# A change to a kernel

A Trainium2 kernel in raw Bass. Each change is traced through the code before it is run; then its result is given, and at the end why.

## The inputs

From the reference program:

~~~python
D_MODEL = 1024
BATCH = 1
SEQ = 256
DEPTH = 1
MEM_LEN = 256
RMS_EPS = 1e-6
NEG_INF = -1e30
FORCE = 1e6
POOL_WINDOWS = (2, 4, 8, 16)
POOL_GROUPS = len(POOL_WINDOWS)
POOL_GROUP_DIM = D_MODEL // 8
POOL_WIDTH = POOL_GROUPS * POOL_GROUP_DIM
NSA_HEADS = 16
NSA_KV_HEADS = 4
NSA_GROUP = NSA_HEADS // NSA_KV_HEADS
HEAD_DIM = 64
NSA_WIDTH = NSA_HEADS * HEAD_DIM
KV_WIDTH = NSA_KV_HEADS * HEAD_DIM
CMP_LEN = 32
CMP_STRIDE = 16
SEL_BLOCK = 64
N_SELECT = 16
WINDOW = 512
NSA_Q_BLOCK = 64
X_HEADS = 4
X_HEAD_DIM = 128
X_WIDTH = X_HEADS * X_HEAD_DIM
N_BUCKETS = 32
MAX_DISTANCE = 128
PEER_HEADS = 8
N_KEYS = 128
N_EXPERTS = N_KEYS * N_KEYS
PEER_QDIM = 256
PEER_HALF = PEER_QDIM // 2
PEER_TOPK = 16
PEER_TOKEN_BLOCK = 128
N_BRANCHES = 3
IN_WIDTHS = (POOL_WIDTH, NSA_WIDTH, 6 * KV_WIDTH, 3 * NSA_HEADS, X_WIDTH, N_BRANCHES * D_MODEL)
IN_SPLITS = tuple(int(s) for s in np.cumsum(IN_WIDTHS)[:-1])
D_IN = int(sum(IN_WIDTHS))
DEPTH_2 = 2
CHUNK = 64
Q_BLOCK = 128
def setup_inputs(seed=0):
    out = dict(first_inputs(seed))
    for name, value in second_inputs(seed + 1).items():
        if name != "x":
            out[name + "_2"] = value
    return out
def setup_inputs(seed=0):
    import zlib
    import numpy as np
    out = dict(_drawn_inputs(seed))
    spreads = {}
    factors = {'pe_k': 64.0,
     'g_mem': 8.0,
     'g_ffn': 5.171,
     'mix_norm_2': 2.75,
     'mla_q_norm_2': 8.0,
     'mla_kv_norm_2': 4.76,
     'ple_norm_2': 21.655}
    for name, (base, spread) in spreads.items():
        noise = np.random.default_rng([zlib.crc32(name.encode()), seed]).standard_normal(out[name].shape)
        drawn = base * np.exp(spread * noise) if base else spread * noise
        out[name] = __import__('jax').numpy.asarray(drawn.astype(out[name].dtype))
    for name, factor in factors.items():
        out[name] = (out[name] * factor).astype(out[name].dtype)
    return out
~~~

## The kernel

This version passes the check below. Parts that the changes do not touch are left out, as marked.

~~~python
import math
from contextlib import ExitStack
import concourse.bass as bass
from concourse import mybir
ALU = mybir.AluOpType
ACT = mybir.ActivationFunctionType
F32 = mybir.dt.float32
U32 = mybir.dt.uint32
F32R = mybir.dt.float32r
I32 = mybir.dt.int32
AX_X = mybir.AxisListType.X
P = 128
T = 256
TT = T // P
D = 1024
DC = D // P
POOL_W, NSA_W, KV_W = 512, 1024, 256
NSA_HEADS, NSA_GROUPS, HEAD = 16, 4, 64
HEADS_PER_GROUP = NSA_HEADS // NSA_GROUPS
CMP_LEN, CMP_STRIDE = 32, 16
N_CMP = (T - CMP_LEN) // CMP_STRIDE + 1
CMP_SLOT = 32
LP = CMP_LEN // 2
# ... lines 24 to 29 left out
MLA_HEADS, ROPE = 8, 64
FOX_HEADS = 8
# ... lines 32 to 46 left out
RING = 4
PANEL = FC * P
GATHERS = 8
LAG = 3
# ... lines 51 to 55 left out
        self.first = 0
# ... lines 57 to 68 left out
def panels_of(eng, job, body, ahead=0, peeled=0):
    for j in range(peeled):
        body(Step(job.first, j, 0, False))
    turns = (job.panels - peeled - ahead) // RING
    done = peeled
    if turns >= 2 and job.first >= RING:
        with eng.Fori(0, turns) as i:
            for j in range(peeled, peeled + RING):
                body(Step(job.first, j, i, True))
        done += turns * RING
    for j in range(done, job.panels):
        body(Step(job.first, j, 0, False))
def over_partitions(row, n):
    return bass.AP(row.tensor, row.offset, [[0, n], [1, row.shape[-1]]])
def build(nc, a, out, onehot, inv_freq):
    ctx = ExitStack()
    with ctx:
        def sb(name, shape, dt=F32):
            return ctx.enter_context(nc.sbuf_tensor(name, shape, dt))
        sems = {}
        def sem(name):
            if name not in sems:
                sems[name] = ctx.enter_context(nc.semaphore(name))
            return sems[name]
        xT = sb("xT", [P, DC, T])
# ... lines 94 to 99 left out
        squares = work[:, :, :, :].rearrange("p n a b -> p (n a b)")
        ident = sb("ident", [P, P])
        ones = sb("ones", [P, P])
# ... lines 103 to 128 left out
        merge = part(24 * T).rearrange("p (c t) -> p c t", c=24)
# ... lines 130 to 216 left out
        p_in = part(4 * 256).rearrange("p (i t d) -> p i t d", i=2, t=2)
# ... lines 218 to 220 left out
        fbias = part(8)
        freq = part(1)
        posi = part(256)
# ... lines 224 to 245 left out
        bank = [ctx.enter_context(nc.psum_tensor(f"bank{i}", [P, 512], F32)) for i in range(RING)]
        psS = [ctx.enter_context(nc.psum_tensor(f"psS{i}", [P, 512], F32)) for i in range(2)]
        psP = ctx.enter_context(nc.psum_tensor("psP", [P, 512], F32))
        psO = ctx.enter_context(nc.psum_tensor("psO", [P, 512], F32))
        toeplitz = nc.dram_tensor("toeplitz", (NSA_HEADS, P, 384), F32, kind="Internal")
        w_in = a["w_in"][0]
        L = range(2)
# ... lines 253 to 299 left out
        for j_ in jobs:
            if j_.name in FIRST_BLOCK:
                j_.split = lambda j, parts=FIRST_BLOCK[j_.name]: parts
            if j_.name in ("mla_o", "fq", "fk", "fv", "ff", "fox_o"):
# ... lines 304 to 313 left out
        landed = [sem(f"landed{k}") for k in range(RING)]
        multiplied = sem("multiplied")
        emptied = [sem(f"emptied{k}") for k in range(RING)]
        high = sem("high")
        low = sem("low")
        def after(st, n):
# ... lines 320 to 329 stand in the diff
            return low, split_no(job_, st) + 1 - sooner
        def high_of(job_, st):
            n = job_.rows(st.j) * job_.width
            if job_.name.startswith("ple"):
                lo = 2048 * (st.j % 2)
                return w_high[:, (job_.split_first + st.j // 2) % 2, lo:lo + n], n, (1, 2, 2)[st.j] if st.j < 3 else 3
            w = w_high1 if job_.name in FIRST_BLOCK else w_high
            return w[:, (job_.split_first + st.j) % 2, 0:n], n, 1
        in_parts = [(j_, k) for j_ in jobs if j_.split for k in range(j_.panels)]
        def first_part(key, s, make):
            if key in ("mla", "fox") and s in (4, 6) or key == "x" and s < 2:
                jb = by_name["merge" if key == "x" else key + "_o"]
                make(jb, Step(jb.first, s if key == "x" else (s - 4) // 2, 0, False))
        def two_on(job_, st):
            if st.per or st.j + 2 < job_.panels:
                return job_, after(st, 2)
            n = job_.split_first + st.j + 2
            if n >= len(in_parts) or (in_parts[n][0].name in ("ffn_in00", "mla_o", "fox_o") and job_ is not in_parts[n][0]):
# ... lines 348 to 377 left out
        for key, us in (("nsa", nsa_units), ("x", x_units), ("mla", mla_units), ("fox", fox_units)):
# ... lines 379 to 383 left out
        class Channel:
            def __init__(self, name, depth):
                self.full, self.free, self.depth = sem(name + "_full"), sem(name + "_free"), depth
                self.put = self.got = 0
            def claim(self, pe):
                if self.put >= self.depth:
                    pe.wait_ge(self.free, self.put - self.depth + 1)
                self.put += 1
                return (self.put - 1) % self.depth
            def take(self, eng):
                self.got += 1
                eng.wait_ge(self.full, self.got)
                return (self.got - 1) % self.depth
        turned_back = []
        chS, chP, chO = Channel("S", 2), Channel("P", 1), Channel("O", 1)
        norms = {}
        def norm(name, src, dst, gain, chunks, after_job=None):
# ... lines 401 to 403 left out
            if chunks == DC:
                whole[name] = len(whole)
        early, whole = {}, {}
        norm("mix", xT, nT, ("g_mix", 0), DC)
        norm("mem", memT, memT, ("g_mem", 0), DC)
        norm("peer", xT, nT, ("g_ffn", 0), DC, "w_o")
        norm("first", xT, xT, ("g_final", 0), DC)
        norm("ffn00", xT, nT, ("ffn_norm_2", 0), DC, "first")
        norm("mix0", xT, nT, ("mix_norm_2", 0), DC, "ffn_out00")
        norm("cq", cqT, cqT, ("mla_q_norm_2", 0), 2)
        norm("ckv", ckvT, ckvT, ("mla_kv_norm_2", 0), 1)
        norm("ffn01", xT, nT, ("ffn_norm_2", 8), DC, "mla_o")
        norm("ple0", xT, nT, ("ple_norm_2", 0), DC, "ffn_out01")
        norm("ffn10", xT, nT, ("ffn_norm_2", 16), DC, "ple0")
        norm("mix1", xT, nT, ("mix_norm_2", 8), DC, "ffn_out10")
        norm("ffn11", xT, nT, ("ffn_norm_2", 24), DC, "fox_o")
# ... lines 420 to 425 stand in the diff
        early_sum = sem("early_sum")
        squared_v, squared_s = sem("squared_v"), sem("squared_s")
        rooted, normed = sem("rooted"), sem("normed")
        src_ready = sem("src_ready")
# ... lines 430 to 432 left out
        def _(sp):
            for jb in jobs:
                def load(st):
                    if not (isinstance(st.number, int) and st.number < RING):
# ... lines 437 to 448 left out
        def _(pool):
# ... lines 450 to 480 left out
            def early_squares(name):
                n = norms[name][0]
                e, after_job, width = early[name]
                total, one = squares[:, 0:width * T], squares[:, 512:512 + width * T]
                pool.wait_ge(normed, n)
                for g in range(DC // width - 1):
# ... lines 487 to 490 left out
                    else:
                        no = by_name[after_job].first + g
                        pool.wait_ge(emptied[no % RING], no // RING + 1)
# ... lines 494 to 500 left out
            def first_lows(name):
                jb = by_name[name]
                for j in range(2):
                    st = Step(jb.first, j, 0, False)
                    wh, n, _ = high_of(jb, st)
                    pool.wait_ge(high, split_no(jb, st) + 1)
                    pool.tensor_tensor(w_low[:, st.slot, 0:n], ring[:, st.slot, 0:n], wh.bitcast(F32), ALU.subtract)\
                        .then_inc(sem("pool_low"), 1)
# ... lines 509 to 516 left out
            for t in range(TT):
                for ph, rows in enumerate(("peer_u", "peer_v")):
# ... lines 519 to 523 left out
                    with pool.Fori(0, PEER_HEADS) as h:
                        pool.wait_ge(sem("ids_ready"), h + (t * PEER_HEADS + 1))
                        for row in range(TOPK):
                            k = row % GATHERS
                            if (t, ph) == (0, 1) and k in BY_PE:
                                n_pe = (row // GATHERS) * len(BY_PE) + BY_PE.index(k)
# ... lines 530 to 533 left out
                                             numbers[:, t, bass.ds(h * TOPK + row, 1)]).then_inc(sem("idcol_ready"), 1)
                            pool.wait_ge(sem("idcol_ready"), h * TOPK + (n + row + 1))
                            pool.sem_inc(sem("gather_turn"), 1)
                            pool.indirect_dma_start(
# ... lines 538 to 543 stand in the diff
                if name != "peer":
                    early_squares(name)
        @block.scalar
        def _(act):
# ... lines 548 to 567 left out
                return act.activation(dst, src, ACT.Copy)
            def from_P(dst, cols=slice(0, 512), rows=slice(0, P), name="turned"):
                chP.take(act)
# ... lines 571 to 581 stand in the diff
                chP.take(act)
                if n > 0:
                    act.wait_ge(normed, n)
                act.activation(root[:, :], psP[:, 0:T], ACT.Sqrt, scale=1.0 / (P * c), bias=eps[:, 0:1]).then_inc(rooted, 1)
                act.wait_ge(rooted, n + 1)
                act.sem_inc(chP.free, 1)
            def empties(name, body):
                jb = by_name[name]
                def one(st):
# ... lines 591 to 596 left out
                panels_of(act, jb, one, ahead=2 if jb.split else 0)
# ... lines 598 to 610 left out
            def first_high(name):
                for j in range(2):
                    high_part(by_name[name], Step(by_name[name].first, j, 0, False))
            def attention(key):
                base, us = unit_base[key]
                n = len(us)
                for s in range(n + 2):
                    first_part(key, s, high_part)
                    if s >= 2:
                        gu, w = base + s - 2, us[s - 2]["width"]
                        if gu >= LAG:
                            act.wait_ge(chO.full, gu - LAG + 1)
                        chP.take(act)
                        copy_out(probT[:, gu % LAG, 0:w], psP[:, 0:w]).then_inc(chP.free, 1)
                        act.wait_ge(chP.free, chP.got)
# ... lines 626 to 635 left out
            def input_T(dst):
                for t in range(TT):
                    for h in range(2):
                        chP.take(act)
                        copy_out(dst[:, 4 * h:4 * h + 4, t * P:(t + 1) * P], quads(psP[:, :])).then_inc(chP.free, 1)
                act.wait_ge(chP.free, chP.got)
# ... lines 642 to 646 left out
            act.wait_ge(chP.free, chP.got)
# ... lines 648 to 651 left out
            copy_out(table[0:NSA_HEADS, 0:T], psP[0:NSA_HEADS, 0:T]).then_inc(chP.free, 1)
            act.wait_ge(chP.free, chP.got)
# ... lines 654 to 699 left out
            copy_out(vc, psP[:, 0:HEAD]).then_inc(chP.free, 1)
            act.wait_ge(chP.free, chP.got)
# ... lines 702 to 704 left out
            for t in range(TT):
                chP.take(act)
                copy_out(pcmpT[:, t], quads(psP[:, :])).then_inc(chP.free, 1)
            act.wait_ge(chP.free, chP.got)
# ... lines 709 to 714 left out
            def turn_back(dst, quarters, high_too=None):
                for t in range(TT):
                    for h in range(quarters):
# ... lines 718 to 721 left out
                        copy_out(dst[:, 4 * h:4 * h + 4, t * P:(t + 1) * P], quads(psP[:, :])).then_inc(chP.free, 1)
                act.wait_ge(chP.free, chP.got)
# ... lines 724 to 731 left out
            for j in range(4):
                high_ahead(by_name["nsa_out"], Step(by_name["nsa_out"].first, j, 0, False))
                act.wait_ge(sem("merged"), j + 1)
                copy_out(n_high2[:, 2 * j:2 * j + 2, :], merge[:, 2 * j:2 * j + 2, :]).then_inc(sem("m_high"), 1)
            high_of_each("w_o")
            norm_root("peer")
            for j in range(PEER_HEADS):
# ... lines 739 to 742 left out
                if j == 1:
                    for q in range(4):
                        chP.take(act)
                        copy_out(subT[:, 4 * q:4 * q + 4, :], quads(psP[:, :])).then_inc(chP.free, 1)
                    act.wait_ge(chP.free, chP.got)
                    act.sem_inc(sem("sub_T"), 1)
                if j == 2:
                    for t in range(TT):
                        for h in range(2):
                            chP.take(act)
                            copy_out(hrow[:, t, 512 * h:512 * h + 512], psP[:, :]).then_inc(chP.free, 1)
                    act.wait_ge(chP.free, chP.got)
                    act.sem_inc(sem("hrow_T"), 1)
            for t in range(TT):
# ... lines 757 to 760 left out
                if t == 0:
                    act.wait_ge(sem("weights"), 1)
                    with act.Fori(0, SLOTS // GATHERS) as i:
                        for n, k in enumerate(BY_PE):
                            act.wait_ge(sem("pe_rows"), i * len(BY_PE) + (n + 1))
                            act.sem_inc(sem("act_turn"), 1)
                            copy_out(wcol[:, n:n + 1], wgt[:, 0, bass.ds(i * GATHERS + k, 1)]).then_inc(sem("wcol_ready"), 1)
# ... lines 768 to 780 stand in the diff
                    act.wait_ge(norm_pair, PAIRS * whole[name] + q + 1)
                    copy_out(n_high[:, 2 * q:2 * q + 2, :], nT[:, 2 * q:2 * q + 2, :]).then_inc(sem("n_high"), 1)
            def ffn_gates(i, s_):
                jb, jo = by_name[f"ffn_in{i}{s_}"], by_name[f"ffn_out{i}{s_}"]
# ... lines 785 to 789 left out
                def one(st):
# ... lines 791 to 804 left out
                        at_ = st.at(lambda j: 2 * (j // 2))
                        dst = h_high[:, bass.ds(at_, 2), :] if st.per else h_high[:, at_:at_ + 2, :]
                        copy_out(dst, sgate[:, (st.j // 2 + k0) % 2, :].rearrange("p (c t) -> p c t", c=2))\
                            .then_inc(sem("h_high"), 1)
# ... lines 809 to 817 stand in the diff
            act.activation(cosT[0:ROPE, :], ang[0:ROPE, 0, :], ACT.Sin, scale=0.5).then_inc(sem("sines"), 1)
            act.activation(sinT[0:ROPE, :], ang[0:ROPE, 0, :], ACT.Sin).then_inc(sem("sines"), 1)
            norm_root("cq")
            norm_root("ckv")
# ... lines 822 to 826 left out
            def uq_out(st, bk):
# ... lines 828 to 830 left out
                copy_out(rope_in[0:ROPE, :], bk[0:ROPE, T:2 * T])
# ... lines 832 to 842 left out
            for i in L:
                chP.take(act)
                copy_out(pT[:, i].rearrange("p c t -> p (c t)"), psP[:, :]).then_inc(chP.free, 1)
            act.wait_ge(chP.free, chP.got)
# ... lines 847 to 855 left out
            def ple_gates(name):
# ... lines 857 to 859 left out
                def one(st):
# ... lines 861 to 896 left out
            for t in range(TT):
                for h in range(2):
                    chP.take(act)
                    copy_out(xrow[:, t, 512 * h:512 * h + 512], psP[:, :]).then_inc(sem("out_rows"), 1)
# ... lines 901 to 903 left out
        def _(pe):
            def products(name, ready=None, only=None, pairs_ready=None):
# ... lines 906 to 908 left out
                def one(st):
# ... lines 910 to 940 left out
                    for n_, (dst, ops) in enumerate(groups):
                        for k in range(c):
                            if pairs_ready and st.j == 0 and n_ == 0 and k % 2 == 0:
                                pe.wait_ge(pairs_ready[0], pairs_ready[1] + k // 2 + 1)
                            for i_, (wt, act_) in enumerate(passes):
                                lhs, rhs = ops(wt, act_, k)
# ... lines 947 to 953 stand in the diff
            def all_left(name):
                last = by_name[name].first + by_name[name].panels
                for k in range(RING):
                    pe.wait_ge(emptied[k], (last - 1 - k) // RING + 1)
            def turn(pieces):
                chP.claim(pe)
                for o, src in pieces:
                    n, m = src.shape[0], src.shape[1]
                    mm = pe.transpose(psP[0:m, o:o + n], src, ident[0:n, 0:n])
                mm.then_inc(chP.full, 1)
            def norm_sum(name):
# ... lines 965 to 971 stand in the diff
                else:
                    e, after_job, width = early[name]
                    pe.wait_ge(early_sum, e + 1)
                    chP.claim(pe)
                    for k in range(width):
                        pe.matmul(psP[:, 0:T], ones[:, :], squares[:, k * T:(k + 1) * T], start=(k == 0), stop=False)
                    pe.wait_ge(squared_v, n + 1)
                    for k in range(width):
                        mm = pe.matmul(psP[:, 0:T], ones[:, :], squares[:, 1024 + k * T:1024 + (k + 1) * T], start=False,
                                       stop=(k == width - 1))
                mm.then_inc(chP.full, 1)
            def attention(key):
                base, us = unit_base[key]
                n = len(us)
                for s in range(n + LAG):
                    if s < n:
                        u = us[s]
                        ps = psS[chS.claim(pe)]
                        half = u["width"] - T
                        for t, (lo, hi) in enumerate(((0, half), (half, u["width"]))):
                            for k, (ql, kr) in enumerate(zip(u["lhs"], u["rhs"])):
                                mm = pe.matmul(ps[:, lo:hi], ql[:, t * P:(t + 1) * P], kr[:, 0:hi - lo],
                                               start=(k == 0), stop=(k == len(u["lhs"]) - 1))
                        mm.then_inc(chS.full, 1)
# ... lines 996 to 999 left out
                    if s >= LAG:
# ... lines 1001 to 1004 left out
                        for t, pieces in SEGS[u["width"]]:
                            for k, (c, kt) in enumerate(pieces):
                                mm = pe.matmul(psO[:, lo + t * dv:lo + (t + 1) * dv], probT[:, gu % LAG, c * P:(c + 1) * P],
                                               u["v"][kt], start=(k == 0), stop=(k == len(pieces) - 1))
                        mm.then_inc(chO.full, 1)
# ... lines 1010 to 1025 left out
            pe.matmul(psP[0:NSA_HEADS, 0:T], rel[0:BUCKETS, :], hot[0:BUCKETS, :], start=True, stop=True).then_inc(chP.full, 1)
# ... lines 1027 to 1038 left out
            for l in range(LP):
                mm = pe.matmul(psP[0:HEAD, 0:4 * N_CMP], w_cmp[:, 0, l, :], blkk[:, l, :, 0:N_CMP], start=(l == 0), stop=(l == LP - 1))
            mm.then_inc(chP.full, 1)
            chP.claim(pe)
            for l in range(LP):
                mm = pe.matmul(psP[:, 0:HEAD], blkv[:, l].rearrange("p g c -> p (g c)"), w_cmp[:, 1, l, :],
                               start=(l == 0), stop=(l == LP - 1))
            mm.then_inc(chP.full, 1)
            pe.wait_ge(sem("kc_ready"), 1)
            all_left("vx")
            for par in range(2):
                ps = psS[chS.claim(pe)]
                lo = HEAD * par
                for t in range(TT):
                    for g in (par, par + 2):
                        for r in range(HEADS_PER_GROUP):
                            o = (t * NSA_HEADS + g * HEADS_PER_GROUP + r) * 16
                            mm = pe.matmul(ps[:, o:o + N_CMP], qT[lo:lo + HEAD, (g // 2) * 4 + r, t * P:(t + 1) * P],
                                           kcT[lo:lo + HEAD, g // 2, :], start=True, stop=True)
                mm.then_inc(chS.full, 1)
# ... lines 1059 to 1062 left out
            for g in range(NSA_GROUPS):
                ps = psS[chS.claim(pe)]
                lo = CMP_SLOT * g
                for t in range(TT):
                    for r in range(HEADS_PER_GROUP):
                        o = t * T + r * HEAD
                        mm = pe.matmul(ps[:, o:o + HEAD], pcmpT[lo:lo + N_CMP, t, r, :], vc[lo:lo + N_CMP, :],
                                       start=True, stop=True)
                mm.then_inc(chS.full, 1)
            pe.wait_ge(sem("pooled"), 1)
            pe.wait_ge(sem("grp_in"), 16)
            for half in range(2):
                ps = psS[chS.claim(pe)]
                for g in (2 * half, 2 * half + 1):
                    mm = pe.matmul(ps[:, (g % 2) * T:(g % 2 + 1) * T], w_grp[:, g, :], uT[:, g, :], start=True, stop=True)
                mm.then_inc(chS.full, 1)
# ... lines 1079 to 1083 left out
            products("merge", (sem("merge_low"), PAIRS))
# ... lines 1085 to 1091 left out
            def key_scores(t, pair):
                ps = psS[chS.claim(pe)]
                for j in range(4):
                    c = 4 * pair + j
                    mm = pe.matmul(ps[:, j * P:(j + 1) * P], qpT[:, c, t * P:(t + 1) * P], subT[:, c, :], start=True, stop=True)
                mm.then_inc(chS.full, 1)
            def queries_left(pair):
                for n in (q_first + 2 * pair, q_first + 2 * pair + 1):
                    pe.wait_ge(emptied[n % RING], n // RING + 1)
# ... lines 1101 to 1120 left out
            def row_sum(lhs, rhs, start, stop):
                for q in range(2):
                    mm = pe.matmul(bank[q][:, :], lhs, rhs[:, 512 * q:512 * q + 512] if rhs.shape[-1] > 512 else rhs,
                                   start=start, stop=stop)
                return mm
# ... lines 1126 to 1137 left out
            for t in range(TT):
                pe.wait_ge(sem("experts_done"), t + 1)
                for q in range(2):
                    ps = psS[chS.claim(pe)]
# ... lines 1142 to 1148 stand in the diff
                products(f"ffn_in{i}{s}", pairs_ready=(sem("n_low"), PAIRS * split_norms.index(n)))
                products(f"ffn_out{i}{s}", pairs_ready=(sem("h_low"), (2 * i + s) * (FC // 2)))
            ffn(0, 0)
            norm_sum("mix0")
            products("cq", pairs_ready=(norm_pair, PAIRS * whole["mix0"]))
            products("ckv")
            norm_sum("cq")
            norm_sum("ckv")
            products("uq", (normed, norms["cq"][0] + 1))
            products("ukv", (normed, norms["ckv"][0] + 1))
            all_left("ukv")
            pe.wait_ge(sem("rope_go"), 2 + MLA_HEADS)
            pe.wait_ge(sem("p_in"), 32)
            for i in L:
                turn([(c * T + t * P, p_in[:, i, t, c * P:(c + 1) * P]) for c in range(2) for t in range(TT)])
# ... lines 1164 to 1166 left out
            products("mla_o", (sem("o_low"), 10))
# ... lines 1168 to 1170 left out
            products("ple0", pairs_ready=(sem("n_low"), PAIRS * split_norms.index("ple0")))
            ffn(1, 0)
            norm_sum("mix1")
            products("fq", pairs_ready=(sem("n_low"), PAIRS * split_norms.index("mix1")))
# ... lines 1175 to 1179 left out
            for t in range(TT):
                for j in range(t + 1):
                    mm = pe.matmul(ps[:, t * FOX_HEADS:(t + 1) * FOX_HEADS], tri[:, j, t * P:(t + 1) * P], logf[:, j, :],
                                   start=(j == 0), stop=(j == t))
            mm.then_inc(chS.full, 1)
            pe.wait_ge(sem("forget"), 4)
            for h2 in range(FOX_HEADS // 2):
                ps = psS[chS.claim(pe)]
                for j in range(2):
                    h = 2 * h2 + j
                    for t in range(TT):
                        mm = pe.matmul(ps[:, j * T:(j + 1) * T], logf_wide[:, t, h * P:(h + 1) * P], tri[:, t, :],
                                       start=(t == 0), stop=(t == TT - 1))
                mm.then_inc(chS.full, 1)
# ... lines 1194 to 1197 left out
            products("fox_o", (sem("o_low"), 14))
            ffn(1, 1)
            norm_sum("ple1")
            products("ple1", pairs_ready=(sem("n_low"), PAIRS * split_norms.index("ple1")))
            norm_sum("final")
            pe.wait_ge(normed, norms["final"][0] + 1)
            for t in range(TT):
                for q in range(2):
                    turn([(j * P, xT[:, 4 * q + j, t * P:(t + 1) * P]) for j in range(4)])
        @block.vector
        def _(dve):
# ... lines 1209 to 1213 left out
            def tt(o, x, y, op):
                return dve.tensor_tensor(o, x, y, op)
# ... lines 1216 to 1218 left out
                return dve.scalar_tensor_tensor(out=o, in0=x, scalar=s, in1=y, op0=op0, op1=op1)
            def ready(name):
                dve.sem_inc(src_ready, 1)
# ... lines 1222 to 1228 stand in the diff
                    width = early[name][2]
                    x_ = src[:, c - width:c, :]
                    tt(squares[:, 1024:1024 + width * T].rearrange("p (c t) -> p c t", c=width), x_, x_, ALU.mult)\
                        .then_inc(squared_v, 1)
# ... lines 1233 to 1236 left out
                def low_half(q):
# ... lines 1238 to 1240 left out
                    tt(n_low[:, h_, :], nT[:, h_, :], n_high[:, h_, :].bitcast(F32), ALU.subtract).then_inc(sem("n_low"), 1)
                for k in range(c):
                    ins = stt(dst[:, k, :], src[:, k, :], gains[:, g + k:g + k + 1], rstd[:, :], ALU.mult, ALU.mult)
                    if name == "first" and k < c - 1:
                        ins.then_inc(sem("first_chunk"), 1)
                    elif c == DC and k % 2 and k < c - 1:
# ... lines 1247 to 1249 left out
                ins.then_inc(normed, 1)
                dve.wait_ge(normed, n + 1)
                if c == DC:
                    dve.sem_inc(norm_pair, PAIRS if name == "first" else 1)
# ... lines 1254 to 1256 left out
            def low_part(jb, st):
                wh, n, _ = high_of(jb, st)
                dve.wait_ge(high, split_no(jb, st) + 1)
                tt(w_low[:, st.slot, 0:n], ring[:, st.slot, 0:n], wh.bitcast(F32), ALU.subtract).then_inc(low, 1)
# ... lines 1261 to 1264 left out
            def first_low(name):
                for j in range(2):
                    low_part(by_name[name], Step(by_name[name].first, j, 0, False))
            def low_after(name):
                low_ahead(by_name[name], Step(by_name[name].first, by_name[name].panels - 1, 0, False))
            def o_low(n, high, whole=nT, low_=n_low):
                for t in range(TT):
                    for h in range(whole.shape[1] // 4):
# ... lines 1273 to 1275 left out
                        tt(low_[x_], whole[x_], high[x_].bitcast(F32), ALU.subtract).then_inc(sem("o_low"), 1)
            def empties(name, body):
                jb = by_name[name]
                def one(st):
# ... lines 1280 to 1284 left out
            def settle(name):
                last = by_name[name].first + by_name[name].panels
                for k in range(RING):
                    dve.wait_ge(emptied[k], (last - 1 - k) // RING + 1)
            def halves(ap):
                return ap.rearrange("p (c t) -> p c t", c=2)
            def attention(key):
                base, us = unit_base[key]
                n = len(us)
                for s in range(n + LAG):
# ... lines 1295 to 1303 left out
                    if s < n:
# ... lines 1305 to 1307 left out
                        stt(soft[:, sl, 0:w], ps[:, 0:w], v["scale"], v["mask"][:, 0:w], ALU.mult, ALU.add).then_inc(chS.free, 1)
                        dve.wait_ge(chS.free, chS.got)
# ... lines 1310 to 1330 left out
                dve.wait_ge(chO.free, chO.got)
# ... lines 1332 to 1351 left out
            dve.wait_ge(emptied[(last.first) % RING], last.first // RING + 1)
            dve.wait_ge(emptied[(last.first + 1) % RING], (last.first + 1) // RING + 1)
# ... lines 1354 to 1371 left out
            for par in range(2):
# ... lines 1373 to 1375 left out
                tt(mine(scmp, N_CMP), mine(ps[:, :].rearrange("p (n c) -> p n c", c=16), N_CMP), mine(bcmp, N_CMP),
                   ALU.add).then_inc(chS.free, 1)
            dve.wait_ge(chS.free, chS.got)
# ... lines 1379 to 1381 left out
            tt(scmp, scmp, over_c(cstat[:, 0]), ALU.subtract).then_inc(sem("cmp_scores"), 1)
# ... lines 1383 to 1388 left out
            dve.wait_ge(emptied[g_last % RING], g_last // RING + 1)
# ... lines 1390 to 1397 left out
            for g in range(NSA_GROUPS):
                ps = psS[chS.take(dve)]
                dve.tensor_copy(o_nsa[:, :, 256 * g:256 * g + 256], halves(ps[:, :])).then_inc(chS.free, 1)
            for half in range(2):
# ... lines 1402 to 1405 left out
                ins.then_inc(chS.free, 1)
            dve.wait_ge(chS.free, chS.got)
# ... lines 1408 to 1420 left out
            for k in range(RING):
                dve.wait_ge(emptied[k], (m_last - k) // RING + 1)
# ... lines 1423 to 1426 left out
            tt(merge[:, 0:8, :], merge[:, 0:8, :], merge[:, 16:24, :], ALU.add).then_inc(sem("two_merged"), 1)
            dve.wait_ge(sem("two_merged"), 1)
            low_after("x_out")
            def m_part(j):
                dve.wait_ge(sem("m_high"), j + 1)
                h_ = slice(2 * j, 2 * j + 2)
                tt(m_low[:, h_, :], merge[:, h_, :], n_high2[:, h_, :].bitcast(F32), ALU.subtract).then_inc(sem("m_low"), 1)
            for j in range(4):
# ... lines 1435 to 1441 left out
                tt(merge[:, h_, :], merge[:, h_, :], merge[:, 8 + 2 * j:10 + 2 * j, :], ALU.add).then_inc(sem("merged"), 1)
# ... lines 1443 to 1456 left out
            def choose(t, h):
# ... lines 1458 to 1470 left out
                if h % 2:
                    dve.sem_inc(chS.free, 1)
# ... lines 1473 to 1502 left out
            def gates_of(t):
                g3 = gate[:, t].rearrange("p (h k) -> p h k", h=8)
                b0 = best[:, :, 0:1]
                top_b = bass.AP(b0.tensor, b0.offset, [list(b0.ap[0]), [16, 8], [0, 16]])
                tt(g3, best, top_b, ALU.subtract).then_inc(sem("best_ready"), 1)
                dve.wait_ge(sem("gate_exp"), t + 1)
                link(dve.tensor_reduce(gsum, g3, AX_X, ALU.add))
                link(dve.reciprocal(gsum, gsum))
                gs_b = bass.AP(gsum.tensor, gsum.offset, [list(gsum.ap[0]), [1, 8], [0, 16]])
                link(tt(g3, g3, gs_b, ALU.mult))
# ... lines 1513 to 1531 left out
            def sum_rows(t, lo, rounds, others=()):
                before = (2 * t + 1) * ROUNDS + lo
                with dve.Fori(0, rounds) as i:
                    for k in range(GATHERS):
# ... lines 1536 to 1539 left out
                        stt(yacc[:, t, :], gath[:, k, :], wgt[:, t, bass.ds(i * GATHERS + (lo * GATHERS + k), 1)], yacc[:, t, :],
                            ALU.mult, ALU.add).then_inc(sem("rows_used"), 1)
# ... lines 1542 to 1546 left out
            for t in range(TT):
                if t == 0:
                    for h in range(PEER_HEADS):
                        dot_head(t, h)
                        if h + AHEAD < PEER_HEADS:
                            choose(t, h + AHEAD)
                    dve.wait_ge(sem("rows_used"), SLOTS + GATHERS)
                else:
                    dot_rows(t, 0, ROUNDS)
                dve.sem_inc(sem("dots_ready"), 1)
                if t == 0:
                    gates_of(0)
                dve.wait_ge(sem("gelu_done"), t + 1)
                link(tt(wgt[:, t], wgt[:, t], gate[:, t], ALU.mult))
                dve.sem_inc(sem("weights"), 1)
                link(dve.memset(yacc[:, t], 0.0))
                if t == 0:
                    for h in range(PEER_HEADS):
                        choose(1, h)
                        sum_rows(t, h * PER_HEAD, PER_HEAD, BY_PE)
                    gates_of(1)
                    dve.wait_ge(sem("pe_sum"), 1)
                    for q in range(2):
                        y_ = yacc[:, t, 512 * q:512 * q + 512]
                        link(tt(y_, bank[q][:, :], y_, ALU.add))
# ... lines 1572 to 1583 stand in the diff
                jb, jo = by_name[f"ffn_in{i}{s}"], by_name[f"ffn_out{i}{s}"]
                k0 = pairs_done[0]
                pairs_done[0] += FC // 2
# ... lines 1587 to 1589 left out
                def one(st):
# ... lines 1591 to 1593 left out
                    gate_slot = (st.slot - 1) % RING
                    g_uses = (jb.first + st.j - 1) // RING + 1
# ... lines 1596 to 1599 left out
                    tt(sg, halves(bank[st.slot][:, :]), sg, ALU.mult).then_inc(emptied[st.slot], 1)
# ... lines 1601 to 1606 left out
                    tt(h_low[:, both, :], sg, h_high[:, both, :].bitcast(F32), ALU.subtract).then_inc(sem("h_low"), 1)
# ... lines 1608 to 1610 left out
                for j in range(DC):
# ... lines 1612 to 1615 left out
                    stt(xT[:, j, :], bank[st.slot][:, 0:T], 0.5, xT[:, j, :], ALU.mult, ALU.add).then_inc(emptied[st.slot], 1)
                settle(f"ffn_out{i}{s}")
            def ple(i):
# ... lines 1619 to 1621 left out
                def one(st):
# ... lines 1623 to 1626 left out
                    gate_slot = (st.slot - 1) % RING
                    g_uses = (by_name[name].first + st.j - 1) // RING + 1
# ... lines 1629 to 1633 left out
                    x_ = xT[:, bass.ds(at_, 2), :] if st.per else xT[:, at_:at_ + 2, :]
                    sg = halves(sgate[:, (st.j // 2 + k0) % 2, :])
                    tt(sg, halves(bank[st.slot][:, :]), sg, ALU.mult).then_inc(emptied[st.slot], 1)
                    dve.wait_ge(emptied[st.slot], st.uses + 1)
                    if st.per:
                        dve.sem_inc(sem("dve_turn"), 1)
                    tt(x_, x_, sg, ALU.add).then_inc(sem("sgate_free"), 1)
# ... lines 1641 to 1647 stand in the diff
            dve.wait_ge(sem("pos_in"), 48)
            R = slice(0, ROPE)
            link(dve.tensor_copy(posf[R, :], posi[R, :].bitcast(I32)))
            link(ts(ang[R, 0], posf[R, :], freq[R, 0:1], ALU.mult))
            link(ts(ang[R, 1], ang[R, 0], INV_TWO_PI, ALU.mult))
            link(ts(ang[R, 1], ang[R, 1], MAGIC, ALU.add))
            link(ts(ang[R, 1], ang[R, 1], -MAGIC, ALU.add))
            for part_ in TWO_PI_PARTS:
                link(stt(ang[R, 0], ang[R, 1], -part_, ang[R, 0], ALU.mult, ALU.add))
# ... lines 1657 to 1659 left out
            link(tt(cosT[R, :], cosT[R, :], cosT[R, :], ALU.mult))
            ts(cosT[R, :], cosT[R, :], -2.0, ALU.mult, 1.0, ALU.add)
            link(ts(sinT[0:32, :], sinT[0:32, :], -1.0, ALU.mult))
# ... lines 1663 to 1687 left out
            for i in L:
                dve.wait_ge(sem("p_high"), i + 1)
                tt(p_low[:, i], pT[:, i], p_high[:, i].bitcast(F32), ALU.subtract).then_inc(sem("p_low"), 1)
# ... lines 1691 to 1730 left out
            dve.tensor_copy(cumq, ps[:, 0:16].rearrange("p (t h) -> p t h", t=TT)).then_inc(chS.free, 1)
            for h2 in range(FOX_HEADS // 2):
                ps = psS[chS.take(dve)]
                ts(ncum[:, 2 * h2:2 * h2 + 2, P:3 * P], halves(ps[:, :]), -1.0, ALU.mult)
                ts(ncum[:, 2 * h2:2 * h2 + 2, 0:P], halves(ps[:, :])[:, :, 0:P], -1.0, ALU.mult).then_inc(chS.free, 1)
            dve.wait_ge(chS.free, chS.got)
# ... lines 1737 to 1753 left out
def kernel(**inputs):
# ... lines 1755 to 1762 left out
    freq = np.concatenate([half, half])[:, None]
# ... lines 1764 to 1776 left out
~~~

## The check

Each version is built for the chip and then run in the instruction-level simulator with its race detector on. The run must end, and the outputs must be finite and agree with the reference within bounds. A version can fail by a data race, a semaphore race, a deadlock, NaN or inf, wrong values, a read of memory that it has not written, or a refusal by the build. The simulator fills memory that was never written with NaN and refuses most reads of bytes that still belong to an earlier tile.

## Change 1, to the kernel above

~~~diff
--- before.py
+++ after.py
@@ -320,10 +320,11 @@
             return Step(st.origin, st.j + n, st.turn, st.per)
         def split_no(job_, st):
             return st.number - job_.first + job_.split_first
+        BY_POOL = ("merge", "ffn_in00", "mla_o", "fox_o")
         def low_written(job_, st):
             order = [j_.name for j_ in jobs]
-            sooner = sum(2 for key in ("merge", "mla_o", "fox_o") if order.index(key) < order.index(job_.name))
-            if job_.name in ("merge", "mla_o", "fox_o"):
+            sooner = sum(2 for key in BY_POOL if order.index(key) < order.index(job_.name))
+            if job_.name in BY_POOL:
                 if st.j < 2:
                     return sem("pool_low"), sooner + st.j + 1
                 sooner += 2
@@ -420,6 +421,9 @@
         norm("ple1", xT, nT, ("ple_norm_2", 8), DC, "ffn_out11")
         norm("final", xT, xT, ("final_norm_2", 0), DC, "ple1")
         late = [name for name in norms if name not in early]
+        def squares_by_act(name):
+            n = late.index(name)
+            return n + 1 + (n >= late.index("first"))
         PAIRS = DC // 2
         split_norms = ["ffn00", "ffn01", "ple0", "ffn10", "mix1", "ffn11", "ple1"]
         norm_pair = sem("norm_pair")
@@ -538,6 +542,7 @@
                                 gath[:, k, :], None, src,
                                 bass.IndirectOffsetOnAxis(ap=idcol[:, k:k + 1].bitcast(U32), axis=0)
                             ).then_inc(sem(f"rows_in{k}"), 16)
+            first_lows("ffn_in00")
             for name in early:
                 if name in ("ffn01", "ffn11"):
                     first_lows(early[name][1])
@@ -571,11 +576,13 @@
                 copy_out(dst, psP[rows, cols]).then_inc(chP.free, 1)
             def quads(ap):
                 return ap.rearrange("p (c t) -> p c t", c=4)
+            def by_chunk(ap):
+                return ap[:, 0:DC * T].rearrange("p (c t) -> p c t", c=DC)
             def prepare_root():
                 act.activation(unused[:, 0:1], eps[:, 0:1], ACT.Sqrt)
             def norm_root(name):
                 n, src, dst, g, c = norms[name]
-                if name in late:
+                if name in late and name != "first":
                     act.wait_ge(src_ready, late.index(name) + 1)
                     act.activation(squares[:, 0:c * T].rearrange("p (c t) -> p c t", c=c)[:, :, P:T], src[:, 0:c, P:T],
                                    ACT.Square).then_inc(squared_s, 1)
@@ -768,13 +775,13 @@
                             act.wait_ge(sem("wcol_ready"), i * len(BY_PE) + (n + 1))
                             act.activation(diag[:, n, :], ident[:, :], ACT.Copy, scale=wcol[:, n:n + 1])\
                                 .then_inc(sem("diagonal"), 1)
+                    act.wait_ge(sem("added"), 2)
+                    act.activation(by_chunk(squares)[:, :, 0:P], xT[:, :, 0:P], ACT.Square).then_inc(squared_s, 1)
+            act.wait_ge(sem("experts_done"), TT)
+            first_high("ffn_in00")
+            act.wait_ge(sem("added"), 3)
+            act.activation(by_chunk(squares)[:, 0:4, P:T], xT[:, 0:4, P:T], ACT.Square).then_inc(squared_s, 1)
             norm_root("first")
-            act.wait_ge(normed, norms["first"][0] + 1)
-            for i in L:
-                act.dma_start(p_in[:, i], a["p_2"][i, 0].rearrange("(t p) d -> p t d", p=P)).then_inc(sem("p_in"), 16)
-            act.dma_start(posi[0:ROPE, :].bitcast(I32), over_partitions(a["positions_2"], ROPE)).then_inc(sem("pos_in"), 16)
-            act.dma_start(freq[0:ROPE, :], inv_freq).then_inc(sem("pos_in"), 16)
-            act.dma_start(fbias, over_partitions(a["fox_b_f_2"], P)).then_inc(sem("pos_in"), 16)
             ffn_pairs = [0]
             def norm_high(name):
                 for q in range(PAIRS):
@@ -809,9 +816,14 @@
                 panels_of(act, jb, one, ahead=2)
                 prepare_root()
                 high_of_each(jo.name)
-            first_high("ffn_in00")
             norm_root("ffn00")
             norm_high("ffn00")
+            act.wait_ge(normed, norms["first"][0] + 1)
+            for i in L:
+                act.dma_start(p_in[:, i], a["p_2"][i, 0].rearrange("(t p) d -> p t d", p=P)).then_inc(sem("p_in"), 16)
+            act.dma_start(posi[0:ROPE, :].bitcast(I32), over_partitions(a["positions_2"], ROPE)).then_inc(sem("pos_in"), 16)
+            act.dma_start(freq[0:ROPE, :], inv_freq).then_inc(sem("pos_in"), 16)
+            act.dma_start(fbias, over_partitions(a["fox_b_f_2"], P)).then_inc(sem("pos_in"), 16)
             ffn_gates(0, 0)
             norm_root("mix0")
             act.wait_ge(sem("angles"), 1)
@@ -947,7 +959,7 @@
                                 mm = pe.matmul(dst, lhs, rhs, start=(k == 0 and i_ == 0), stop=(k == c - 1 and i_ == len(passes) - 1))
                     mm.then_inc(multiplied, 1)
                 if only is None:
-                    panels_of(pe, jb, one, peeled=RING if name == "merge" else 0)
+                    panels_of(pe, jb, one, peeled=RING if name in ("merge", "ffn_in00") else 0)
                 else:
                     for j in only:
                         one(Step(jb.first, j, 0, False))
@@ -965,7 +977,7 @@
                 n, src, dst, g, c = norms[name]
                 if name in late:
                     pe.wait_ge(squared_v, n + 1)
-                    pe.wait_ge(squared_s, late.index(name) + 1)
+                    pe.wait_ge(squared_s, squares_by_act(name))
                     chP.claim(pe)
                     for k in range(c):
                         mm = pe.matmul(psP[:, 0:T], ones[:, :], squares[:, k * T:(k + 1) * T], start=(k == 0), stop=(k == c - 1))
@@ -1142,7 +1154,15 @@
                     for j in range(4):
                         mm = pe.transpose(ps[:, j * P:(j + 1) * P], yacc[:, t, (4 * q + j) * P:(4 * q + j + 1) * P], ident[:, :])
                     mm.then_inc(chS.full, 1)
-            norm_sum("first")
+                pe.wait_ge(squared_s, squares_by_act("first") - 1 + t)
+                if t == 0:
+                    chP.claim(pe)
+                for k in range(DC):
+                    if t == TT - 1 and k == 4:
+                        pe.wait_ge(squared_v, norms["first"][0] + 1)
+                    mm = pe.matmul(psP[:, t * P:(t + 1) * P], ones[:, :], squares[:, k * T + t * P:k * T + (t + 1) * P],
+                                   start=(k == 0), stop=(k == DC - 1))
+            mm.then_inc(chP.full, 1)
             def ffn(i, s):
                 n = f"ffn{i}{s}"
                 norm_sum(n)
@@ -1222,7 +1242,10 @@
             def do_norm(name):
                 n, src, dst, g, c = norms[name]
                 sq = squares[:, 0:c * T].rearrange("p (c t) -> p c t", c=c)
-                if name in late:
+                if name == "first":
+                    dve.sem_inc(src_ready, 1)
+                    tt(sq[:, 4:8, P:T], src[:, 4:8, P:T], src[:, 4:8, P:T], ALU.mult).then_inc(squared_v, 1)
+                elif name in late:
                     dve.sem_inc(src_ready, 1)
                     tt(sq[:, :, 0:P], src[:, 0:c, 0:P], src[:, 0:c, 0:P], ALU.mult).then_inc(squared_v, 1)
                 else:
@@ -1572,12 +1595,12 @@
                 else:
                     sum_rows(t, 0, ROUNDS)
                 dve.sem_inc(sem("experts_done"), 1)
-            for t in range(TT):
                 for q in range(2):
                     ps = psS[chS.take(dve)]
                     x_ = xT[:, 4 * q:4 * q + 4, t * P:(t + 1) * P]
                     tt(x_, ps[:, :].rearrange("p (c t) -> p c t", c=4), x_, ALU.add).then_inc(chS.free, 1)
-            dve.wait_ge(chS.free, chS.got)
+                    dve.wait_ge(chS.free, chS.got)
+                    dve.sem_inc(sem("added"), 1)
             do_norm("first")
             pairs_done = [0]
             def ffn(i, s):
@@ -1641,7 +1664,6 @@
                 for j in range(by_name[name].panels):
                     one(Step(by_name[name].first, j, 0, False))
                 dve.wait_ge(sem("sgate_free"), pairs_done[0] + 2)
-            first_low("ffn_in00")
             do_norm("ffn00")
             ffn(0, 0)
             do_norm("mix0")
~~~

### Trace

1. The hunks, in order.
 - Helpers: `BY_POOL` adds "ffn_in00" to the jobs whose first two low parts count on `pool_low`.
 - Norm list: `squares_by_act(name)` gives a `squared_s` target with one extra from "first" on.
 - Pool: `first_lows("ffn_in00")` after the gathers, touching `w_low`, `ring`, `w_high` and `pool_low`.
 - Act helpers: `by_chunk` added; `norm_root("first")` skips its square.
 - Act experts: inside `if t == 0`, a wait on `added` >= 2 and a Square of xT columns 0:P into `squares`. After the loop come a wait on `experts_done`, `first_high("ffn_in00")`, a wait on `added` >= 3 and a Square of chunks 0:4, P:T.
 - Act: five DMAs (`p_in`, `posi`, `freq`, `fbias`) move behind `norm_high("ffn00")`.
 - PE `products`: "ffn_in00" gets four peeled panels.
 - PE `norm_sum`: the `squared_s` target is replaced.
 - PE experts loop: sums for "first" in psP, one half per t.
 - DVE `do_norm`: "first" squares only chunks 4:8, P:T.
 - DVE experts loop: adds into xT move inside the t loop, each followed by an `added` increment.
 - DVE: `first_low("ffn_in00")` goes.

2. `squared_s` numbering. Let f be the index of "first" in `late`. Earlier norms give n + 1, so the last earlier one is f. "first" now makes two increments on act, f+1 and f+2. `squares_by_act("first")` = f+2, so PE waits f+1 at t=0 and f+2 at t=1. The next late norm has index f+1 and waits f+3, which is act's next increment. The numbers agree.

3. Coverage of `squares`. Act writes eight chunks of columns 0:P, then chunks 0:4 of P:T; DVE writes chunks 4:8 of P:T. At t=0 PE reads columns 0:P of all chunks. At t=1, k=0..3 read act's part and k=4..7 follow `squared_v` >= n+1. Every byte has a writer. Act's wait on `added` >= 3 covers q=0 of t=1, which is xT chunks 0:4, exactly its input.

4. psP. PE claims at t=0 and increments `chP.full` once after t=1. The two groups use columns 0:128 and 128:256 of one bank. The second start=True clears the bank's written bits after the first group is finished, and by the Trainium skill's page "PSUM — Partial Sum Buffer" it clears bits and not data. The first half keeps its sum. `chP.take(act)` occurs once, in `norm_root("first")`, so the counts match.

5. DVE against PE over psS. For t=0 PE waits `experts_done` >= 1 and fills two psS slots; DVE incremented that just before, then takes two. DVE waits `chS.free` >= `chS.got` after each add, so each `added` increment follows a completed add. This part alone makes no cycle.

6. When can act's wait on `added` >= 2 be met? DVE at t=0 runs, in program order: `dve.sem_inc(sem("dots_ready"), 1)`, `gates_of(0)`, the wait on `gelu_done` >= 1, the `weights` increment, then for h in 0..7 `choose(1, h)` and `sum_rows(...)`, then `gates_of(1)`, `pe_sum`, the bank adds, `experts_done`, and only then the adds with `added` 1 and 2. So `added` = 2 lies behind `gates_of(1)`.

7. What does `gates_of(1)` need? It writes g3 for t=1 with `.then_inc(sem("best_ready"), 1)` and then runs `dve.wait_ge(sem("gate_exp"), t + 1)`, that is `gate_exp` >= 2. The exponential of `gate[:, 1]` has to be made between those two lines. The name and the following sum and reciprocal mark a softmax exponential, which the Trainium skill's big-picture page assigns to ScalarE. The suspicion: does act still reach that exponential?

8. Act's order. Its loop is `for t in range(TT):`, four left-out lines 757 to 760, then `if t == 0:`. The whole `if` body is visible: the wait on `weights`, the Fori with the `pe_rows` waits, `act_turn`, `wcol_ready`, the diagonal, and after the Fori the new `act.wait_ge(sem("added"), 2)` with its Square. No `gate_exp` increment stands there. The lines that make the exponential are left out, so each possible place needs a test.
 - In the pass t=1, in lines 757 to 760: this is behind the new wait.
 - In the pass t=0, before `if t == 0`: the exponential of t=1 needs `best_ready` = 2, which DVE reaches only after `dve.wait_ge(sem("gelu_done"), 1)`, eight `choose` and eight `sum_rows` over gathered rows. The rows share eight `gath` slots, and the BY_PE slots are emptied by PE, whose diagonals come from the act Fori after this point. Such a place would already have stopped the earlier version, which passes.
 - After the loop: also behind the new wait.
 So the exponential for t=1 comes after `added` >= 2 in act's stream.

9. With numbers. After the diagonal Fori, act holds at `added` >= 2 with `added` = 0. DVE finishes `sum_rows` for h=7, raises `best_ready` to 2 and holds at `gate_exp` >= 2 with the value 1. PE can finish its diagonal sums for t=0 and then holds at `experts_done` >= 1. Only DVE can raise `added`, after `gate_exp` = 2; the exponential behind act's wait is what gives that value. Before the change act went straight from the Fori to the pass t=1, and the wait was met. The cycle is closed: act on DVE, DVE on act, on every schedule.

10. Could anything else supply `added`? It is a new semaphore, and its only increment is `dve.sem_inc(sem("added"), 1)` behind `experts_done`. The act sequencer cannot pass the wait either, since later instructions stand behind it in that stream.

11. Remaining places. `low_written` with "ffn_in00" adds 2 to `sooner` for later jobs, and the Pool call `first_lows("ffn_in00")` supplies two increments of `pool_low`; "merge" is before and "mla_o" after it, so the order holds. The target on the DVE counter `low` falls by two through `sooner` for later jobs. Peeling four panels takes panels 0 and 1 out of the Fori, so the branch on `st.j < 2` is taken for these two panels alone. Whether `squares`, inside `work`, shares bytes with something used during t=1 of the experts rests on left-out lines 94 to 99 and is not settled; the Square is never reached. The moved DMAs keep a wait on `normed` for "first" and still precede their readers.

12. Weighing. The counts of `squared_s`, `pool_low` and psP agree. The cycle of `added` and `gate_exp` does not depend on timing and comes before any access whose aliasing is in doubt. The forecast is a hang in the experts phase: act waits for xT's first half while DVE waits for the second token block's exponential.

Verdict before the run: it deadlocks (chance of passing: 4 in 100).

### Result

The version deadlocked.

~~~text
DeadlockException: Deadlock detected!
simulate(): machine quiescent with 13 timeline(s) still parked — deadlock:
  Core 0: DVE waits for ACT, ACT waits for DVE.
  The program has branches, so an instruction said to be still to come may never run.
  Core 0: DVE is stuck at I-13202 (TensorReduce, kernel.py:1532): gate_exp (Sem173) is 1 and must be >= 2. ACT I-2825 (Activation, kernel.py:765) would add 1, but comes 2 instructions after I-2823, where ACT is stuck.
  Core 0: ACT is stuck at I-2823 (Activation, kernel.py:779): added (Sem179) is 0 and must be >= 2. DVE I-13217 (EventSemaphore, just before kernel.py:1235) would add 1, but comes 8 instructions after I-13202,
~~~

## Trying a fix

Step 9 found this: `added` is 0 at ACT's new wait for 2, and `gate_exp` is 1 at DVE's wait for 2. ACT I-2825 at line 765 confirms step 8's placement in pass t=1. The repair moves the wait and its Square behind that pass.

~~~diff
--- before.py
+++ after.py
@@ -776,6 +776,6 @@
                             act.activation(diag[:, n, :], ident[:, :], ACT.Copy, scale=wcol[:, n:n + 1])\
                                 .then_inc(sem("diagonal"), 1)
-                    act.wait_ge(sem("added"), 2)
-                    act.activation(by_chunk(squares)[:, :, 0:P], xT[:, :, 0:P], ACT.Square).then_inc(squared_s, 1)
+            act.wait_ge(sem("added"), 2)
+            act.activation(by_chunk(squares)[:, :, 0:P], xT[:, :, 0:P], ACT.Square).then_inc(squared_s, 1)
             act.wait_ge(sem("experts_done"), TT)
             first_high("ffn_in00")
~~~

ACT now issues the exponential before waiting for `added`, so DVE can finish `gates_of(1)` and the first adds. PE's wait for the first square stands before its own wait for `experts_done` = 2, which needs nothing more from PE. Counts on `squared_s` stay the same. The main risk is now reached for the first time: `squares` may share bytes with live expert data, and the new Pool low parts are untested. Chance of passing: 73 in 100.

The patched version passed the check.

The run confirms that the cycle is gone and that the counts hold in the simulator; the patched version was not run on a chip. It shows no conflict over `squares` at the new place, and none over the Pool low parts, the risks the forecast named. That `experts_done` = 2 needs nothing more from PE rested partly on left-out lines of the row loops; the run bears it out. The patch cures the fault without adding a wait. The first Square now follows ACT's pass t = 1, but still precedes its wait for `experts_done`, so it may overlap DVE's last `sum_rows`.

## Why change 1 failed

The deciding rule is that an engine's stream runs in order, so an instruction behind an unmet wait cannot supply what the other engine needs before it can meet that wait. It comes from the code and the message. Before the change no wait on `added` stood in ACT's stream. A chip would hang too (not run): the Trainium skill's page "Debugging Trainium Hangs" names unsatisfiable semaphore waits as a cause.

The trace in hindsight. Steps 6 to 9 decided it and hold. Step 8 placed the exponential by elimination, because lines 757 to 760 were left out; the message bears the placement out. The doubt in step 11 about `squares` sharing bytes was not settled by the deadlock, which came before the first new Square. The patched version passed with that Square behind ACT's pass t = 1, so its run does not show what the Square would have met at its first place.

To carry over. When a wait on another engine's later result is added to an engine's stream, list what the other engine must receive, directly or through a third, before it gives the result, and check that none of it is issued behind the new wait in the waiting stream. In a loop, look especially for work of the next pass hoisted into this one, as `gates_of(1)` was at t = 0.
